# A change to a kernel

A Trainium2 kernel in Tile. Each change is traced through the code before it is run; then its result is given, and at the end why.

## The inputs

From the reference program:

~~~python
D_MODEL = 2048
BATCH = 1
SEQ = 512
DEPTH = 1
GMLP_WIDTH = 1024
GMLP_GROUPS = 8
GMLP_GROUP_DIM = GMLP_WIDTH // GMLP_GROUPS
CHUNK = 128
ATTN_HEADS = 8
HEAD_DIM = 128
ATTN_WIDTH = ATTN_HEADS * HEAD_DIM
Q_LORA_RANK = 512
IDX_HEADS = 16
IDX_HEAD_DIM = 64
IDX_ROPE_DIM = 32
INDEX_TOPK = 256
QUERY_BLOCK = 128
ROPE_THETA = 10000.0
FFN_HIDDEN = -(-8 * D_MODEL // (3 * 256)) * 256
N_MOD = 6
NORM_EPS = 1e-6
COL_UV = 0
COL_QLAT = COL_UV + 2 * GMLP_WIDTH
COL_K = COL_QLAT + Q_LORA_RANK
COL_V = COL_K + ATTN_WIDTH
COL_KIDX = COL_V + ATTN_WIDTH
COL_IDXW = COL_KIDX + IDX_HEAD_DIM
COL_GATE = COL_IDXW + IDX_HEADS
IN_COLS = COL_GATE + 2 * D_MODEL
kernel_name = "hybrid_gmlp_dsa_gated_block"
_drawn_inputs = setup_inputs
def setup_inputs(seed: int = 0) -> dict:
    key = jax.random.key(seed)
    ks = iter(jax.random.split(key, 32))
    f32 = jnp.float32
    def nrm(shape, scale):
        return jax.random.normal(next(ks), shape, f32) * scale
    def gain(shape):
        return 1.0 + 0.1 * jax.random.normal(next(ks), shape, f32)
    L = DEPTH
    return {
        "x": nrm((BATCH, SEQ, D_MODEL), 1.0),
        "c": nrm((BATCH, D_MODEL), 1.0),
        "w_mod": nrm((L, D_MODEL, N_MOD * D_MODEL), 0.5 * D_MODEL ** -0.5),
        "b_mod": nrm((L, N_MOD * D_MODEL), 0.01),
        "g_pre_mix": gain((L, D_MODEL)),
        "g_post_mix": gain((L, D_MODEL)),
        "w_in": nrm((L, D_MODEL, IN_COLS), D_MODEL ** -0.5),
        "gmlp_ln_g": gain((L, GMLP_WIDTH)),
        "gmlp_ln_b": nrm((L, GMLP_WIDTH), 0.02),
        "gmlp_w_s": nrm((L, GMLP_GROUPS, CHUNK, CHUNK), CHUNK ** -0.5),
        "gmlp_b_s": gain((L, GMLP_GROUPS, CHUNK)),
        "q_lat_norm_g": gain((L, Q_LORA_RANK)),
        "w_q_up": nrm((L, Q_LORA_RANK, ATTN_WIDTH), Q_LORA_RANK ** -0.5),
        "w_qidx_up": nrm((L, Q_LORA_RANK, IDX_HEADS * IDX_HEAD_DIM), Q_LORA_RANK ** -0.5),
        "kidx_ln_g": gain((L, IDX_HEAD_DIM)),
        "kidx_ln_b": nrm((L, IDX_HEAD_DIM), 0.02),
        "w_proj_a": nrm((L, GMLP_WIDTH, D_MODEL), GMLP_WIDTH ** -0.5),
        "w_proj_b": nrm((L, ATTN_WIDTH, D_MODEL), ATTN_WIDTH ** -0.5),
        "w_out": nrm((L, D_MODEL, D_MODEL), D_MODEL ** -0.5),
        "g_pre_ffn": gain((L, D_MODEL)),
        "g_post_ffn": gain((L, D_MODEL)),
        "w_ffn_gate": nrm((L, D_MODEL, FFN_HIDDEN), D_MODEL ** -0.5),
        "w_ffn_up": nrm((L, D_MODEL, FFN_HIDDEN), D_MODEL ** -0.5),
        "w_ffn_down": nrm((L, FFN_HIDDEN, D_MODEL), FFN_HIDDEN ** -0.5),
    }
def setup_inputs(seed=0):
    import zlib
    import numpy as np
    out = dict(_drawn_inputs(seed))
    spreads = {}
    factors = {'b_mod': 3.15,
     'gmlp_ln_b': 21.95,
     'q_lat_norm_g': 2.831,
     'kidx_ln_g': 3.442,
     'kidx_ln_b': 8.0,
     'gmlp_ln_g': 2.705}
    for name, (base, spread) in spreads.items():
        noise = np.random.default_rng([zlib.crc32(name.encode()), seed]).standard_normal(out[name].shape)
        drawn = base * np.exp(spread * noise) if base else spread * noise
        out[name] = __import__('jax').numpy.asarray(drawn.astype(out[name].dtype))
    for name, factor in factors.items():
        out[name] = (out[name] * factor).astype(out[name].dtype)
    return out
~~~

## The kernel

This version passes the check below. Parts that the changes do not touch are left out, as marked.

~~~python
from contextlib import ExitStack
import numpy as np
import concourse.bass as bass
import concourse.tile as tile
from concourse import mybir
from concourse.masks import make_identity
F32 = mybir.dt.float32
F32R = mybir.dt.float32r
I32 = mybir.dt.int32
AF = mybir.ActivationFunctionType
ALU = mybir.AluOpType
AX = mybir.AxisListType
P = 128
S = 512
D = 2048
KD = D // P
FF = 5632
KF = FF // P
H = 8
HI = 16
HT = 256
EPS = 1e-6
FILL = -3.3e38
MARK = -3.4028e38
NEG = -1e30
DMA_AHEAD = 4
SPLIT_AHEAD = 2
FILL_UNITS = 5
KA = 5
PREP_RATE = 0.6
MODS_M = 20
LAST = 3
EV_SLACK = 0.0
PE_SLACK = 0.3
V_GPM, V_GOM, V_GPF, V_GOF, V_QG, V_LG, V_LB, N_VEC = 0, 16, 32, 48, 64, 68, 76, 84
class Side:
    def __init__(self, name, gen):
        self.name, self.gen, self.hold, self.ready, self.done = name, gen, 0, 0.0, False
        self.kind, self.arg = "ev", 0.0
        self.advance()
    def advance(self):
        try:
            self.kind, self.arg = next(self.gen)
        except StopIteration:
            self.done = True
class Step:
    def __init__(self, src, mm, n=1024, dur=5.2, post=None, pre=None, cost=0.0):
        self.src, self.mm, self.n, self.dur, self.post, self.pre, self.cost = src, mm, n, dur, post, pre, cost
def build(tc, a, out):
    nc = tc.nc
    with ExitStack() as ctx:
        ctx.enter_context(tc.manual_schedule())
        body(ctx, tc, nc, a, out)
def body(ctx, tc, nc, a, out):
    PSUM = bass.MemoryType.PSUM
    sy, gq = nc.sync, nc.gpsimd
    def tt(o, x, y, op):
        nc.vector.tensor_tensor(out=o, in0=x, in1=y, op=op)
    def ts(o, x, s1, op0, s2=None, op1=None):
        kw = {} if op1 is None else {"op1": op1}
        nc.vector.tensor_scalar(out=o, in0=x, scalar1=s1, scalar2=s2, op0=op0, **kw)
    def stt(o, x, s, y, op0, op1, **kw):
        nc.vector.scalar_tensor_tensor(out=o, in0=x, scalar=s, in1=y, op0=op0, op1=op1, **kw)
    def act(o, x, f, **kw):
        nc.scalar.activation(o, x, f, **kw)
    def f32(t):
        return t.bitcast(F32)
    def split(src, h, l):
        nc.scalar.copy(h, src)
        tt(l, src, f32(h), ALU.subtract)
    def pool(name, side="left", **kw):
        return tc.alloc_tile_pool(name=name, bufs=1, side=side, **kw)
    const = ctx.enter_context(tc.tile_pool(name="const", bufs=1))
    wp = ctx.enter_context(tc.tile_pool(name="wp", bufs=1))
    pp = ctx.enter_context(tc.tile_pool(name="pp", bufs=1, space=PSUM))
    drp = ctx.enter_context(tc.tile_pool(name="drp", bufs=1, space=bass.MemoryType.DRAM))
    def ps_mm(name="ps"):
        return pp.tile([P, 512], F32, name=name, tag="mm", bufs=4)
    def ps_aux(name="pa"):
        return pp.tile([P, 512], F32, name=name, tag="aux", bufs=4)
    def banks(name):
        return [ps_mm(name) if i < 4 else ps_aux(name) for i in range(8)]
    plan = []
# ... lines 84 to 86 left out
    def start(name, gen):
        side.append(Side(name, gen))
        side[-1].ready = max(now["ve"], now["pe"]) + 1.0
        side.sort(key=lambda s: s.name in ("mods", "index"))
# ... lines 91 to 106 left out
    def fetch(i):
        raw = wp.tile([P, 1024], F32, name="wraw", tag="wraw", bufs=3)
        sy.dma_start(raw[:, :plan[i].n], plan[i].src)
        loaded[i] = raw
    def load(i):
        pump()
        if not stream and i < len(plan) and i not in loaded:
            fetch(i)
    stream, used = [], {"row": 0}
    def pump():
        while stream:
            what, i = stream[0]
            if what == "w":
                if i >= 3 and i - 3 not in parts:
                    return
                fetch(i)
            else:
                if len(mods.raw) >= used["row"] + 3:
                    return
                mods.load(i)
            stream.pop(0)
    def divide(i):
        if i < len(plan) and i not in parts:
            while i not in loaded:
                load(i)
            st, raw = plan[i], loaded[i]
            h = wp.tile([P, 1024], F32R, name="wh", tag="wh", bufs=3)
            l = wp.tile([P, 1024], F32R, name="wl", tag="wl", bufs=3)
            split(raw[:, :st.n], h[:, :st.n], l[:, :st.n])
            parts[i] = (h, l)
    def ahead():
        return DMA_AHEAD if prepared["n"] == KD else DMA_AHEAD - 1
    def run():
        post, pcost = None, 0.0
        for i, st in enumerate(plan):
            if post:
                post()
# ... lines 144 to 173 left out
        if post:
            post()
    def mm3(ps, wh, wl, xh, xl, first, last):
        nc.tensor.matmul(ps, wl, xh, start=first, stop=False)
        nc.tensor.matmul(ps, wh, xh, start=False, stop=False)
        nc.tensor.matmul(ps, wh, xl, start=False, stop=last)
    def nat3(ps, xh, xl, wh, wl, first, last):
        nc.tensor.matmul(ps, xl, wh, start=first, stop=False)
        nc.tensor.matmul(ps, xh, wh, start=False, stop=False)
        nc.tensor.matmul(ps, xh, wl, start=False, stop=last)
    ident = const.tile([P, P], F32, name="ident")
    make_identity(nc, ident)
    ones = const.tile([P, P], F32, name="ones")
    nc.vector.memset(ones, 1.0)
    eps = const.tile([P, 1], F32, name="eps")
    nc.vector.memset(eps, EPS)
    vec = const.tile([P, N_VEC], F32, name="vec")
    bmod = const.tile([P, 96], F32, name="bmod")
    macc = const.tile([P, 2, 96], F32, name="macc")
    mod = const.tile([P, 96], F32, name="mod")
    gsm = const.tile([P, KD], F32, name="gsm")
    gsf = const.tile([P, KD], F32, name="gsf")
    gg = const.tile([P, 32], F32, name="gg")
    q_d = drp.tile([H, P, S], F32, name="q_d")
    k_d = drp.tile([H, P, S], F32, name="k_d")
    kn_d = drp.tile([8, P, 512], F32, name="kn_d")
    v_d = drp.tile([H, P, 4, P], F32, name="v_d")
    qi_d = drp.tile([3, 4, P, 512], F32R, name="qi_d")
    x1_d = drp.tile([4, P, D], F32, name="x1_d")
    gg_d = drp.tile([32, P], F32, name="gg_d")
    xpool = pool("xpool")
    Xh = xpool.tile([P, 2, KD, HT], F32R, name="Xh")
    Xl = xpool.tile([P, 2, KD, HT], F32R, name="Xl")
    def two(t):
        return t.rearrange("p (a t) -> p a t", a=2)
    def xm(t, k):
        return t[:, :, k, :]
    def xs(t, k, tok):
        return t[:, tok // 2, k, (tok % 2) * P:(tok % 2) * P + P]
    def rstd_cols(acc, nt):
        pc = ps_aux("pc")
        for t in range(nt):
            nc.tensor.matmul(pc[:, t:t + 1], acc[:, t * P:(t + 1) * P], ones[:, 0:1], start=True, stop=True)
        return pc
    def rstd_of(pc, nt, n, pl):
        r = pl.tile([P, 4], F32, name="rs", tag="rs", bufs=1)
        act(r[:, :nt], pc[:, :nt], AF.Sqrt, bias=eps[:, 0:1], scale=1.0 / n)
        nc.vector.reciprocal(out=r[:, :nt], in_=r[:, :nt])
        return r
    def row_of(r, nt):
        pb = ps_aux("pb")
        for t in range(nt):
            nc.tensor.matmul(pb[:, t * P:(t + 1) * P], r[:, t:t + 1].to_broadcast([P, P]), ident, start=True, stop=True)
        return pb
    def rstd_row(acc, nt, n, pl):
        return row_of(rstd_of(rstd_cols(acc, nt), nt, n, pl), nt)
    class Mods:
        def __init__(self, name, side_, queue, bufs):
            self.pool, self.queue, self.bufs = pool(name, side_), queue, bufs
            self.cb = self.pool.tile([P, D], F32, name="cb")
            self.raw = {}
        def load(self, i):
            self.raw[i] = []
            for hf in range(2):
                w = self.pool.tile([P, 1024], F32, name="modw", tag="modw", bufs=self.bufs)
                self.queue.dma_start(w, a["w_mod"][i, :, hf * 1024:(hf + 1) * 1024])
                self.raw[i].append(w)
        def half(self, i, hf):
            w = self.raw[i][hf]
            stt(w, w, 1.0, self.cb[:, hf * 1024:(hf + 1) * 1024], ALU.mult, ALU.mult, accum_out=macc[:, hf, i:i + 1])
        def end(self, i):
            stt(mod[:, i:i + 1], macc[:, 0, i:i + 1], macc[:, 1, i:i + 1], bmod[:, i:i + 1], ALU.add, ALU.add)
        def gen(self, rows, cost=2.0):
            rows = list(rows)
            if rows:
                self.load(rows[0])
            for n, i in enumerate(rows):
                for hf in range(2):
                    yield "ev", cost
                    self.half(i, hf)
                self.end(i)
                if n + 1 < len(rows):
                    self.load(rows[n + 1])
    gp = pool("gp", "right")
    vg = gp.tile([P, 4, 1024], F32, name="vg")
    u = gp.tile([P, 8, S], F32, name="u")
    mods = Mods("mp", "left", sy, 6)
    stp = pool("stp")
    xt = [stp.tile([P, 4, S], F32, name=f"xt{g}") for g in range(4)]
    rx = stp.tile([P, S], F32, name="rx")
    def xk(k):
        return xt[k // 4][:, k % 4, :]
    def row(i):
        mods.half(i, 0)
        mods.half(i, 1)
        mods.end(i)
        used["row"] += 1
        pump()
    def begin():
        crow = vg[0:1, 0:2, :].rearrange("p a n -> p (a n)")
        sy.dma_start(crow, a["c"].rearrange("(o n) -> o n", o=1))
        for g in range(4):
            sy.dma_start(xt[g], a["xt"][g])
            if g == 1:
                sy.dma_start(bmod, a["b_mod"])
                sy.dma_start(vec, a["vec"])
        stream.extend([("r", 16), ("r", 0), ("w", 0)])
        n, f, i = 1, 0.0, 1
        while n < KD:
            f += 1.0 if i < KA else PREP_RATE
            while f >= 1.0 and n < KD:
                stream.extend([("r", 16 + n), ("r", n)])
                n, f = n + 1, f - 1.0
            stream.append(("w", i))
            i += 1
        pump()
        pcs = []
        for i in range(4):
            pcs.append(ps_mm("pc"))
            nc.tensor.matmul(pcs[i], ones[0:1, :], crow[:, i * 512:(i + 1) * 512], start=True, stop=True)
        sums = [u[:, 4, :], u[:, 5, :]]
        for k in range(KD):
            if k in (6, 10):
                for i in range(2):
                    i += (k - 6) // 2
                    nc.scalar.copy(mods.cb[:, i * 512:(i + 1) * 512], pcs[i])
            sq = sums[k] if k < 2 else stp.tile([P, S], F32, name="sq", tag="sq", bufs=3)
            act(sq, xk(k), AF.Square)
            if k >= 2:
                tt(sums[k % 2], sums[k % 2], sq, ALU.add)
        tt(sums[0], sums[0], sums[1], ALU.add)
        pc = rstd_cols(sums[0], 4)
        row(16)
        r = rstd_of(pc, 4, D, stp)
        row(0)
        pb = row_of(r, 4)
        tt(xk(0), xk(0), pb, ALU.mult)
        nc.scalar.copy(rx, pb)
    def prep(k):
        if k:
            row(k)
        stt(gsm[:, k:k + 1], mod[:, 16 + k:17 + k], 1.0, vec[:, V_GPM + k:V_GPM + k + 1], ALU.add, ALU.mult)
        act(xk(k), xk(k), AF.Identity, bias=mod[:, k:k + 1], scale=gsm[:, k:k + 1])
        nc.scalar.copy(xm(Xh, k), two(xk(k)))
        if k and k + 1 < KD:
            mods.half(17 + k, 0)
        tt(xm(Xl, k), two(xk(k)), f32(xm(Xh, k)), ALU.subtract)
        if k == 0:
            divide(0)
            mods.half(17 + k, 0)
        if k + 1 < KD:
            mods.half(17 + k, 1)
            mods.end(17 + k)
            used["row"] += 1
            pump()
            tt(xk(k + 1), xk(k + 1), rx, ALU.mult)
    cur = {}
    def natural8(w, key, ks, first, last, post=None, pre=None):
        for k in ks:
            def mm(h, l, k=k):
                if k == first:
                    cur[key] = banks(key)
                for c in range(2):
                    for t in range(4):
                        nat3(cur[key][c * 4 + t], xs(Xh, k, t), xs(Xl, k, t), h[:, c * 512:(c + 1) * 512],
                             l[:, c * 512:(c + 1) * 512], k == first, k == last)
            plan.append(Step(a[w][k], mm, post=post if k == last else None,
                             pre=(lambda k=k: pre(k)) if pre else None))
    def feats8(w, key, ks, first, last, post=None, pre=None):
        for k in ks:
            def mm(h, l, k=k):
                if k == first:
                    cur[key] = banks(key)
                for m in range(8):
                    mm3(two(cur[key][m]), h[:, m * P:(m + 1) * P], l[:, m * P:(m + 1) * P], xm(Xh, k), xm(Xl, k),
                        k == first, k == last)
            plan.append(Step(a[w][k], mm, post=post if k == last else None,
                             pre=(lambda k=k: pre(k)) if pre else None))
    def natural4(src, key, nk, lhs, toks, done, pre=None):
        for kk in range(nk // 2):
            def mm(h, l, kk=kk):
                if kk == 0:
                    cur[key] = {t: ps_mm(key) for t in toks}
                for j in range(2):
                    k = 2 * kk + j
                    for t in toks:
                        xh, xl = lhs(k, t)
                        nat3(cur[key][t], xh, xl, h[:, j * 512:(j + 1) * 512], l[:, j * 512:(j + 1) * 512],
                             k == 0, k == nk - 1)
# ... lines 363 to 365 left out
    def ftile(src, ng, xh, xl, bank, done, m=P, n=S, pre=None):
        key = {}
        for g in range(ng):
            def mm(h, l, g=g):
                if g == 0:
                    key["ps"] = bank()
                o = two(key["ps"][:m]) if n == S else key["ps"][:m, :n]
                for j in range(8):
                    k = g * 8 + j
                    mm3(o, h[:, j * m:(j + 1) * m], l[:, j * m:(j + 1) * m], xh(k), xl(k), k == 0, k == ng * 8 - 1)
            plan.append(Step(src(g), mm, n=8 * m, dur=5.2 * n / S, pre=pre if g == 0 else None,
                             post=(lambda: done(key["ps"])) if g == ng - 1 else None))
    def hx(k):
        return xm(Xh, k)
    def lx(k):
        return xm(Xl, k)
    def xlhs(k, t):
        return xs(Xh, k, t), xs(Xl, k, t)
    def prep_by(n):
        while prepared["n"] < min(n, KD):
            prep(prepared["n"])
            prepared["n"] += 1
            if prepared["n"] == KD:
                start("mods", mods.gen(range(32, 32 + MODS_M)))
    def prep_rate(k, n):
        prepared["f"] += n
        while prepared["f"] >= 1.0:
            prepared["f"] -= 1.0
            prep_by(prepared["n"] + 1)
        prep_by(k + 2)
    def gv_half():
        for i in range(8):
            nc.scalar.copy(vg[:, i % 4, (i // 4) * 512:(i // 4) * 512 + 512], cur["gps"][i])
    def u_half():
        for i in range(8):
            nc.scalar.copy(u[:, i, :], cur["ups"][i])
    gw = {}
    def rope(pl, dst, src, heads, half, c, s):
        x1, x2 = src[:, :, 0:half], src[:, :, half:2 * half]
        tm = [pl.tile([P, 256], F32, name=f"rt{i}", tag=f"rt{i}", bufs=1) for i in range(4)]
        t1, t2, t3, t4 = [t[:, :heads * half].rearrange("p (h d) -> p h d", d=half) for t in tm]
        tt(t1, x2, s, ALU.mult)
        tt(t3, x1, c, ALU.mult)
        tt(t2, x1, s, ALU.mult)
        tt(t4, x2, c, ALU.mult)
        tt(dst[:, :, 0:half], t3, t1, ALU.subtract)
        tt(dst[:, :, half:2 * half], t4, t2, ALU.add)
    def tables(pl, *names):
        t = {}
        for n in names:
            t[n] = pl.tile([P, 4, 64 if n[3] == "q" else 16], F32, name=n)
            gq.dma_start(t[n], a[n])
        return t
    def rope_q(pl, tab, dst, src, t):
        rope(pl, dst.rearrange("p (h d) -> p h d", d=P), src.rearrange("p (h d) -> p h d", d=P), 4, 64,
             tab["cosq"][:, t:t + 1, :].to_broadcast([P, 4, 64]), tab["sinq"][:, t:t + 1, :].to_broadcast([P, 4, 64]))
    kx = {}
    def k_out():
# ... lines 424 to 427 left out
        for i in range(8):
            e.append(p.tile([P, 512], F32, name=f"kx{i}"))
# ... lines 430 to 433 left out
        def chain():
            for i in range(8):
                yield "ev", 2.2
                rope_q(p, tab, e[i], e[i], i % 4)
                gq.dma_start(kn_d[i], e[i])
        start("krope", chain())
        g = gw["p"] = pool("gw", "right")
        gw["bs"] = g.tile([P, 8, P], F32, name="bs")
        gw["ws"] = g.tile([P, 8, P], F32, name="ws")
        gw["trw"] = g.tile([P, P], F32, name="trw")
# ... lines 444 to 449 left out
    def gv_end():
# ... lines 451 to 454 left out
        def ln():
            yield "ev", 2.0
            mk = g.tile([P, P], I32, name="mk")
            zero = g.tile([P, P], F32, name="zero")
# ... lines 459 to 462 left out
            mv = g.tile([P, 4, 2], F32, name="gmv")
            for t in range(4):
                act(vg[:, t, :], vg[:, t, :], AF.Gelu_apprx_tanh)
                yield "ev", 1.4
                st = g.tile([P, 2, 6], F32, name="gst", tag="gst", bufs=2)
# ... lines 468 to 470 left out
            sd = g.tile([P, 4], F32, name="gsd")
            rs = g.tile([P, 4], F32, name="grs")
# ... lines 473 to 480 left out
    def u_end():
# ... lines 482 to 485 left out
        ya["h"] = ya["p"].tile([P, 8, S], F32R, name="ya_h")
        ya["l"] = ya["p"].tile([P, 8, S], F32R, name="ya_l")
# ... lines 488 to 490 left out
        def sv():
            act(u[:, 0, :], u[:, 0, :], AF.Gelu_apprx_tanh)
            for w in range(8):
# ... lines 494 to 503 left out
                t0 = g.tile([P, P], F32, name="t0", tag="t0", bufs=1)
                stt(t0, rw[:, :P], vec[:, V_LB + w:V_LB + w + 1], bs[:, w, :], ALU.mult, ALU.add)
                t1 = g.tile([P, 4, P], F32, name="t1", tag="t1", bufs=1)
# ... lines 507 to 515 left out
    def ql_start():
        ql["g0"] = pool("gap0")
        ql["mg"] = [ql["g0"].tile([P, S], F32, name=f"mg{j}") for j in range(3)]
        p = ql["p"] = pool("qlp")
        ql["h"] = p.tile([P, 4, S], F32R, name="qlh")
        ql["l"] = p.tile([P, 4, S], F32R, name="qll")
        tp = ql["tp"] = pool("qtp", "right")
        ql["ac"] = tp.tile([P, S], F32, name="qac")
        ql["raw"] = ql["mg"][:3] + [tp.tile([P, S], F32, name="qraw")]
    def ql_done(m):
        def done(ps):
            raw = ql["raw"][m]
            nc.scalar.copy(raw, ps)
            if m == 0:
                act(ql["ac"], raw, AF.Square)
            else:
                sq = ql["tp"].tile([P, S], F32, name="qsq", tag="qsq", bufs=1)
                act(sq, raw, AF.Square)
                tt(ql["ac"], ql["ac"], sq, ALU.add)
            if m == 3:
                start("qln", qln())
# ... lines 537 to 553 left out
    M = {}
    def m_start():
# ... lines 556 to 559 left out
        M["bias"] = [b.tile([P, P * (i + 1)], F32, name=f"bias{i}") for i in range(4)]
        kk = M["kkp"] = pool("kkp", "right")
        M["tri"] = kk.tile([P, P], F32, name="tri")
        M["idxw"] = kk.tile([P, 4, HI], F32, name="idxw")
        M["kk_h"] = kk.tile([P, S], F32R, name="kk_h")
        M["kk_l"] = kk.tile([P, S], F32R, name="kk_l")
        M["kip"] = pool("kip", "right")
        p = M["p"] = pool("kvp")
        for n in ("kidx_ln_g", "kidx_ln_b"):
            M[n] = p.tile([P, 64], F32, name=n)
# ... lines 570 to 572 left out
    def to_heads(dst_d, c, t, ps):
        o = M["p"].tile([P, 512], F32, name="kT", tag="kT", bufs=2)
        nc.scalar.copy(o, ps)
        gq.dma_start(dst_d[c * 4:(c + 1) * 4, :, t * P:(t + 1) * P].rearrange("h p t -> p h t"),
                     o.rearrange("p (h t) -> p h t", t=P))
    def ki_done(ps):
        kiT = ql["tp"].tile([P, S], F32, name="kiT", tag="qsq", bufs=1)[:80]
        nc.scalar.copy(kiT, ps[:80])
        def chain():
            while any(s.name in ("sv", "qln") and not s.done for s in side):
                yield "wait", 0.0
            yield "pe", 1
# ... lines 585 to 589 left out
            start("kt", kt_chain())
            yield "next", 0.0
            yield "ev", 3.5
            kv = kin.rearrange("p (t d) -> p t d", d=P)
            ts(M["idxw"], kv[:, :, 64:80], float(HI ** -0.5 * 64 ** -0.5), ALU.mult)
            mv = p.tile([P, 4, 2], F32, name="kmv")
            for t in range(4):
                st = p.tile([P, 6], F32, name="kst", tag="kst", bufs=2)
                nc.vector.bn_stats(out=st, in_=kv[:, t, 0:64])
                nc.vector.bn_aggr(out=mv[:, t, :], in_=st)
            sd = p.tile([P, 4], F32, name="ksd")
            rs = p.tile([P, 4], F32, name="krs")
            act(sd, mv[:, :, 1], AF.Sqrt, bias=eps[:, 0:1], scale=1.0)
            kn = M["kip"].tile([P, 4, 64], F32, name="kn")
            for t in range(4):
                ts(kn[:, t, :], kv[:, t, 0:64], mv[:, t, 0:1], ALU.subtract)
            nc.vector.reciprocal(out=rs, in_=sd)
            for t in range(4):
                stt(kn[:, t, :], kn[:, t, :], rs[:, t:t + 1], M["kidx_ln_g"], ALU.mult, ALU.mult)
            tt(kn, kn, M["kidx_ln_b"][:, None, :].to_broadcast([P, 4, 64]), ALU.add)
            yield "ev", 4.0
            rope(p, kn, kn, 4, 16, M["cosi"], M["sini"])
            h = M["kip"].tile([P, 4, 64], F32R, name="knh")
            nc.scalar.copy(h, kn)
            two_ = [M["kip"].tile([P, 4, 2, 64], F32, name=f"ks{i}") for i in range(2)]
            for i in range(2):
                nc.scalar.copy(two_[0][:, :, i, :], f32(h))
            tt(two_[1][:, :, 0, :], kn, f32(h), ALU.subtract)
            nc.vector.tensor_copy(two_[1][:, :, 1, :], two_[1][:, :, 0, :])
            yield "pe", 2
            pt = [ps_aux("kt") for _ in range(2)]
# ... lines 621 to 628 left out
        def kt_chain():
            x, p = {}, M["p"]
            def fetch(i):
                if i < 8:
                    x[i] = p.tile([P, 512], F32, name="kn", tag="kn", bufs=2)
                    gq.dma_start(x[i], kn_d[i])
            fetch(0)
            yield "next", 0.0
            yield "next", 0.0
            for i in range(8):
                fetch(i + 1)
                yield "next", 0.0
                yield "pe", 1
                pt = ps_aux("kt")
                for hh in range(4):
                    nc.tensor.transpose(pt[:, hh * P:(hh + 1) * P], x[i][:, hh * P:(hh + 1) * P], ident)
                yield "ev", 0.1
                to_heads(k_d, i // 4, i % 4, pt)
        start("ki", chain())
    ftile(lambda g: a["w_ki"][g], 2, hx, lx, ps_aux, ki_done, m=80)
    def evac(ps):
        if "p" not in M:
            drain("ki")
        out_ = {}
        for n, t in enumerate(ps):
            out_[t] = M["p"].tile([P, 512], F32, name="kev", tag="kev", bufs=4)
            nc.scalar.copy(out_[t], ps[t])
        return out_
    def rope_heads(dst_d, c, last=False):
        def done(ps):
# ... lines 659 to 661 left out
            def chain():
                for t0 in range(0, 4, 2):
                    rs = []
                    for t in range(t0, t0 + 2):
                        yield "ev", 2.2
                        x = p.tile([P, 512], F32, name="krope", tag="krope", bufs=3)
# ... lines 668 to 681 left out
    def v_done(c):
        def done(ps):
            for t, e in evac(ps).items():
                gq.dma_start(v_d[c * 4:(c + 1) * 4, :, t, :].rearrange("h p d -> p h d"),
                             e.rearrange("p (h d) -> p h d", d=P))
        return done
    def qi_done(c):
        def done(ps):
# ... lines 690 to 692 left out
            def chain():
                for t in ps:
# ... lines 695 to 699 left out
                    for g in range(2):
                        q = p.tile([P, 512], F32R, name="qs", tag="krope", bufs=3)
# ... lines 702 to 712 left out
                    for g in range(2):
                        o = p.tile([P, 512], F32R, name="qiT", tag="kT", bufs=2)
# ... lines 715 to 721 left out
    def qlhs(k, t):
        return ql["h"][:, k, t * P:(t + 1) * P], ql["l"][:, k, t * P:(t + 1) * P]
    def index():
        def me():
            return [s for s in side if s.name == "index"][0]
        while "ki" not in M:
            yield "wait", 0.0
        bias, tri = M["bias"], M["tri"]
        ix = M["ixp"] = pool("ixp", "right")
        nc.vector.tensor_copy(bias[0], tri)
        low = ix.tile([P, P], F32, name="low")
        ts(low, tri, FILL / NEG, ALU.mult)
        m8 = ix.tile([P, 4, 8], F32, name="m8")
        todo = [(i, c * 2 + g) for c in range(2) for i in (3, 2, 1) for g in range(2)]
        gran = {}
        def fetch(n):
            if n < len(todo) and n not in gran and f"qi{todo[n][1] // 2}" in M:
                i, g = todo[n]
                gran[n] = ix.tile([P, 512], F32R, name="qT", tag="qT", bufs=2)
                gq.dma_start(gran[n], qi_d[i - 1, g])
        for c in range(2):
# ... lines 743 to 747 left out
            for n, i in enumerate((3, 2, 1)):
                w, acc = P * (i + 1), bias[i]
                h = 0
                while h < 8:
# ... lines 752 to 763 left out
                    for q in pl:
                        rl = ix.tile([P, S], F32, name="rl", tag="rl", bufs=3)
# ... lines 766 to 783 left out
    def chunk(w, c, nk, lhs, toks, done, pre=None):
        natural4(lambda kk: a[w][c, kk], f"{w}{c}", nk, lhs, toks, done, pre)
    G = {}
    def g_start():
# ... lines 788 to 793 left out
        ql["mg"] += [G["gap"].tile([P, S], F32, name=f"mg{j}") for j in range(3, 14)]
        G["ybp"] = pool("ybp")
        G["yb"] = G["ybp"].tile([P, 8, S], F32, name="yb")
# ... lines 797 to 804 left out
        ql["mg"] += [g2.tile([P, S], F32, name=f"mg{j}") for j in range(14, KD)]
# ... lines 806 to 808 left out
    def attention():
        at = G["atp"] = pool("atp", "right")
        bias = M["bias"]
        units = [(h, pr) for h in range(H) for pr in ((0, 3), (1, 2))]
        hd, soft, trans, yps = {}, {}, {}, {}
        def fetch(h):
            if h < H:
                t = [at.tile([P, S], F32, name=n, tag=n, bufs=2) for n in ("qh", "kh", "vh")]
                gq.dma_start(t[0], q_d[h])
                gq.dma_start(t[1], k_d[h])
                gq.dma_start(t[2].rearrange("p (t d) -> p t d", d=P), v_d[h])
                hd[h] = t
        def parts_(pr):
            return [(pr[0], 0), (pr[1], P * (pr[0] + 1))]
        def values(n):
            h, pr = units[n]
            if pr[0] == 0:
                yps[h] = ps_mm("yp")
            pT, vh = trans.pop(n), hd[h][2]
            for i, o in parts_(pr):
                for w in range(i + 1):
                    nc.tensor.matmul(yps[h][:, i * P:(i + 1) * P], vh[:, w * P:(w + 1) * P],
                                     pT[:, o + w * P:o + (w + 1) * P], start=(w == 0), stop=(w == i))
# ... lines 832 to 834 left out
        for s in range(len(units) + 2):
# ... lines 836 to 857 left out
            if s < len(units):
                pr = units[s][1]
                sc = soft[s] = at.tile([P, 640], F32, name="sc", tag="sc", bufs=2)
                mx = at.tile([P, 2], F32, name="mx", tag="mx", bufs=2)
                sm = at.tile([P, 2], F32, name="sm", tag="sm", bufs=2)
# ... lines 863 to 871 left out
            if 1 <= s <= len(units):
                n = s - 1
                pT = trans[n] = at.tile([P, 640], F32, name="pT", tag="pT", bufs=2)
# ... lines 875 to 881 left out
    def gate(w, j, dst, pre=None):
        ftile(lambda g: a[w][j, g], 2, hx, lx, ps_mm, lambda ps: act(dst(), ps, AF.Tanh, scale=0.5), pre=pre)
    def project(w, j, dst, pre=None):
        def done(ps):
            stt(dst(), dst(), 1.0, ps, ALU.add, ALU.mult)
            if w == "w_proj_b":
                tt(ql["mg"][j], ql["mg"][j], dst(), ALU.add)
                merged(j)
        ftile(lambda g: a[w][j], 1, lambda k: two(ya["h"][:, k, :]), lambda k: two(ya["l"][:, k, :]), ps_mm, done,
              pre=pre)
    def gated_a(j):
        gate("w_ga", j, lambda j=j: ql["mg"][j])
        project("w_proj_a", j, lambda j=j: ql["mg"][j])
    gated_a(0)
    chunk("w_qi", 0, 4, qlhs, range(1, 4), qi_done(0))
# ... lines 897 to 902 left out
    for j in range(2, KD):
        gated_a(j)
    gb = {}
    def gb_of(j):
        def tile_():
            if j not in gb:
                gb[j] = G["gbp"].tile([P, S], F32, name="gb", tag="gb", bufs=4)
            return gb[j]
        return tile_
    def b_start():
        drain("after")
        for h in range(H):
            split(G["yb"][:, h, :], ya["h"][:, h, :], ya["l"][:, h, :])
        G["ybp"].release()
        G["gbp"] = pool("gbp")
    def merged(j):
        if j == KD - 4:
            start("merge", merge_all())
        elif j > KD - 4:
            split(two(ql["mg"][j]), xm(Xh, j), xm(Xl, j))
    def merge_all():
        for j in range(KD - 3):
            yield "ev", 0.7
            split(two(ql["mg"][j]), xm(Xh, j), xm(Xl, j))
    first = True
    for j in list(range(KD - 3, KD)) + list(range(KD - 3)):
        gate("w_gb", j, gb_of(j), pre=b_start if first else None)
        first = False
        if j < KD - 3:
            project("w_proj_b", j, gb_of(j))
    for j in range(KD - 3, KD):
        project("w_proj_b", j, gb_of(j))
    O = {}
    def o_start():
        drain("merge", "mods")
        G["mods"].pool.release()
        G["g2"].release()
        G["gbp"].release()
        G["gap"].release()
        ql["g0"].release()
        ya["p"].release()
        O["p"] = p = pool("op")
        O["fp"] = [pool("fp0", "right")]
        stt(gg[:, 0:16], mod[:, 32:48], 0.5, vec[:, V_GOM:V_GOM + 16], ALU.mult, ALU.mult)
        tt(gg[:, 16:32], mod[:, 80:96], vec[:, V_GOF:V_GOF + 16], ALU.mult)
        stt(gsf, mod[:, 64:80], 1.0, vec[:, V_GPF:V_GPF + 16], ALU.add, ALU.mult)
        O["row"] = p.tile([P, D], F32, name="ggrow")
        def rows():
            yield "pe", 1
            pg = ps_aux("pg")
            nc.tensor.transpose(pg[:32, :P], gg, ident)
            yield "ev", 0.1
            e = p.tile([32, P], F32, name="gge")
            nc.scalar.copy(e, pg[:32, :P])
            gq.dma_start(gg_d, e)
            gq.dma_start(O["row"], gg_d[0:16].rearrange("a b -> (a b)").partition_broadcast(P))
        start("rows", rows())
    def mix_start(hf):
        p = O["p"]
        O["mix", hf] = p.tile([P, 2, D], F32, name="mix", tag="mix", bufs=2)
        O["ssq", hf] = p.tile([P, 2, 4], F32, name="ssq", tag="ssq", bufs=2)
    def x_load(hf, i):
        if i == 0:
            drain("mix")
            O["x", hf] = O["p"].tile([P, 2, D], F32, name="xn", tag="xn", bufs=1)
        t, c = i // 4, (i % 4) * 512
        gq.dma_start(O["x", hf][:, t, c:c + 512], a["x"][hf * 2 + t, :, c:c + 512])
    def mix_done(hf, g):
        mix, ssq = O["mix", hf], O["ssq", hf]
        for t in range(2):
            for c in range(2):
                ps, o = O["ps"][t, c], g * 1024 + c * 512
                junk = O["p"].tile([P, 512], F32, name="junk", tag="junk", bufs=2)
                act(junk, ps, AF.Square, scale=0.5, accum_out=ssq[:, t, g * 2 + c:g * 2 + c + 1])
                tt(mix[:, t, o:o + 512], ps, O["row"][:, o:o + 512], ALU.mult)
        if g == 1:
            start("mix", mix_chain(hf))
    def sum_of(ssq, p):
        s = p.tile([P, 1], F32, name="rc", tag="rc", bufs=4)
        nc.vector.reduce_sum(out=s, in_=ssq, axis=AX.X)
        return s
    def root(s):
        act(s, s, AF.Sqrt, bias=eps[:, 0:1], scale=1.0 / D)
    def inv(s):
        nc.vector.reciprocal(out=s, in_=s)
    def mix_chain(hf):
        p, mix, ssq, xn = O["p"], O["mix", hf], O["ssq", hf], O["x", hf]
        ss2 = p.tile([P, 2, 2], F32, name="ss2", tag="ss2", bufs=2)
        def part(x, t, c):
            return x[:, t, c * 1024:(c + 1) * 1024]
        def add(t, c):
            stt(part(mix, t, c), part(mix, t, c), r[t], part(xn, t, c), ALU.mult, ALU.add)
        def square(t, c):
            junk = p.tile([P, 1024], F32, name="junk2", tag="junk2", bufs=1)
            act(junk, part(mix, t, c), AF.Square, accum_out=ss2[:, t, c:c + 1])
            gq.dma_start(x1_d[hf * 2 + t][:, c * 1024:(c + 1) * 1024], part(mix, t, c))
        def norm(t):
            for c in range(2):
                act(part(xn, t, c), part(mix, t, c), AF.Copy, scale=r2[t][:, 0:1])
# ... lines 1002 to 1034 left out
        for kk in range(0, KD, 4):
# ... lines 1036 to 1041 left out
            for j in range(4):
                yield "ev", 0.4
                k = kk + j
                h2 = p.tile([P, HT], F32, name="h2", tag="h2", bufs=2)
                act(h2, pt[j // 2][:, (j % 2) * HT:(j % 2) * HT + HT], AF.Identity, bias=mod[:, 48 + k:49 + k],
                    scale=gsf[:, k:k + 1])
                nc.scalar.copy(Xh[:, hf, k, :], h2)
                tt(Xl[:, hf, k, :], h2, f32(Xh[:, hf, k, :]), ALU.subtract)
    for hf in range(2):
        for g in range(2):
            for k in range(KD):
                def mm(h, l, hf=hf, g=g, k=k):
                    if k == 0:
                        O["ps"] = {(t, c): ps_mm("po") for t in range(2) for c in range(2)}
                    for t in range(2):
                        for c in range(2):
                            nat3(O["ps"][t, c], xs(Xh, k, hf * 2 + t), xs(Xl, k, hf * 2 + t),
                                 h[:, c * 512:(c + 1) * 512], l[:, c * 512:(c + 1) * 512], k == 0, k == KD - 1)
                def pre(hf=hf, g=g, k=k):
                    if hf == 0 and g == 0 and k == 0:
                        o_start()
                    if g == 0 and k == 8:
                        mix_start(hf)
                    if g == 1 and k < 8:
                        x_load(hf, k)
                plan.append(Step(a["w_out"][g, k], mm, dur=2.6, pre=pre,
                                 post=(lambda hf=hf, g=g: mix_done(hf, g)) if k == KD - 1 else None))
    hid = {}
    def hid_of(j):
        if j not in hid:
            hid[j] = O["fp"][-1].tile([P, S], F32, name=f"hid{j}")
        return hid[j]
    def unit(j, hf, pre=None):
        n, o = (S, 0) if hf is None else (HT, hf * HT)
        sg = {}
        def gate_done(ps):
            sg[0] = O["fp"][0].tile([P, S], F32, name="sg", tag="sg", bufs=2)
            act(sg[0][:, :n], ps[:, :n], AF.Silu)
        def up_done(ps):
            tt(hid_of(j)[:, o:o + n], sg[0][:, :n], ps[:, :n], ALU.mult)
        xh = hx if hf is None else lambda k: Xh[:, hf, k, :]
        xl = lx if hf is None else lambda k: Xl[:, hf, k, :]
        ftile(lambda g: a["w_ffn_gate"][j, g], 2, xh, xl, ps_mm, gate_done, n=n, pre=pre)
        ftile(lambda g: a["w_ffn_up"][j, g], 2, xh, xl, ps_mm, up_done, n=n)
    def f_start():
        drain("mix")
        O["p"].release()
        O["fp"].append(pool("fp1", "right"))
    for j in range(FILL_UNITS):
        unit(j, 0)
    for j in range(FILL_UNITS):
        unit(j, 1, f_start if j == 0 else None)
    for j in range(FILL_UNITS, KF):
        unit(j, None)
    E = {}
    def d_start():
        xpool.release()
        p = E["p"] = pool("dp")
        E["row"] = p.tile([P, D], F32, name="frow")
        gq.dma_start(E["row"], gg_d[16:32].rearrange("a b -> (a b)").partition_broadcast(P))
        E["f"] = p.tile([P, 4, 1024], F32, name="fo")
        E["x1"] = p.tile([P, 4, D], F32, name="x1")
        E["ssq"] = p.tile([P, 4, 4], F32, name="fssq")
    def d_split(k):
        hh = E["p"].tile([P, S], F32R, name="hh", tag="hh", bufs=3)
        hl = E["p"].tile([P, S], F32R, name="hl", tag="hl", bufs=3)
        split(hid[k], hh, hl)
        E[k] = hh, hl
    def f_of(t, g, c):
        return E["f"][:, t, c * 512:(c + 1) * 512] if g == 0 else hid[t * 2 + c]
    def d_evac(t, g):
        for c in range(2):
            ps = E["ps"][t, c]
            o = g * 1024 + c * 512
            junk = E["p"].tile([P, 512], F32, name="junk", tag="junk", bufs=2)
            act(junk, ps, AF.Square, accum_out=E["ssq"][:, t, g * 2 + c:g * 2 + c + 1])
            tt(f_of(t, g, c), ps, E["row"][:, o:o + 512], ALU.mult)
    def d_mm(t, k, h, l):
        hh, hl = E[k]
        for c in range(2):
            nat3(E["ps"][t, c], hh[:, t * P:(t + 1) * P], hl[:, t * P:(t + 1) * P], h[:, c * 512:(c + 1) * 512],
                 l[:, c * 512:(c + 1) * 512], k == 0, k == KF - 1)
    def d_end(t):
        d_evac(t, 1)
        r = sum_of(E["ssq"][:, t, :], E["p"])
        root(r)
        inv(r)
        f, o = E["f"][:, t, :], out[t]
        stt(f, f, r, E["x1"][:, t, :1024], ALU.mult, ALU.add)
        sy.dma_start(o[:, :1024], f)
        for c in range(2):
            f, n = f_of(t, 1, c), 1024 + c * 512
            stt(f, f, r, E["x1"][:, t, n:n + 512], ALU.mult, ALU.add)
            sy.dma_start(o[:, n:n + 512], f)
    for g in range(2):
        for k in range(KF):
            def mm(h, l, g=g, k=k):
                if k == 0:
                    b = banks("dn")
                    E["ps"] = {(t, c): b[t * 2 + c] for t in range(4) for c in range(2)}
                if g == 0 or k < KF - LAST:
                    for t in range(4):
                        d_mm(t, k, h, l)
                    return
                E["w", k] = h, l
                for t in range(4 if k == KF - 1 else 0):
                    for kk in range(KF - LAST, KF):
                        d_mm(t, kk, *E["w", kk])
                    d_end(t)
            def pre(g=g, k=k):
                if g == 0 and k == 0:
                    d_start()
                    d_split(0)
                    d_split(1)
                if k + 2 < KF:
                    d_split(k + 2)
                elif g == 0:
                    d_split(k + 2 - KF)
                if g == 1 and k == 4:
                    for t in range(4):
                        gq.dma_start(E["x1"][:, t, :], x1_d[t])
            def post(g=g):
                for t in range(4):
                    d_evac(t, 0)
            plan.append(Step(a["w_ffn_down"][g, k], mm, pre=pre, post=post if g == 0 and k == KF - 1 else None))
    begin()
    prep_by(1)
    run()
    E["p"].release()
    O["fp"][1].release()
    O["fp"][0].release()
def _rope(seq, dim):
    inv = (np.float32(1.0) / (np.float32(10000.0) ** (np.arange(0, dim, 2, dtype=np.float32) / np.float32(dim))))
    ang = np.arange(seq, dtype=np.float32)[:, None] * inv.astype(np.float32)[None, :]
    return np.cos(ang), np.sin(ang)
def _tiles(w, g=8, m=P):
    K, M = w.shape
    return w.reshape(K // (P * g), g, P, M // m, m).transpose(3, 0, 2, 1, 4).reshape(M // m, K // (P * g), P, g * m)
def _col(v, n):
    return np.asarray(v).reshape(n, P).T
# ... lines 1182 to 1221 left out
def program(shapes):
    import concourse.bacc as bacc
    nc = bacc.Bacc("TRN2", target_bir_lowering=False, num_devices=1)
    aps = {n: nc.dram_tensor(f"in_{n}_dram", s, F32, kind="ExternalInput").ap() for n, s in shapes.items()}
    out = nc.dram_tensor("out_0_dram", (4, P, D), F32, kind="ExternalOutput").ap()
    with tile.TileContext(nc) as tc:
        build(tc, aps, out)
    return nc
def kernel(**inputs):
    from concourse.bass_utils import run_bass_kernel_spmd
    arrays = layout(inputs)
    nc = program({n: v.shape for n, v in arrays.items()})
    r = run_bass_kernel_spmd(nc, [{f"in_{n}_dram": v for n, v in arrays.items()}], core_ids=[0])
    got = np.asarray(r.results[0]["out_0_dram"])
    return np.ascontiguousarray(got.reshape(1, S, D))
~~~

## The check

Each version is built for the chip and then run in the instruction-level simulator with its race detector on. The run must end, and the outputs must be finite and agree with the reference within bounds. A version can fail by a data race, a semaphore race, a deadlock, NaN or inf, wrong values, a read of memory that it has not written, or a refusal by the build. The simulator fills memory that was never written with NaN and refuses most reads of bytes that still belong to an earlier tile. Tile gives a tile its slot at its first write; tiles of one tag take their slots in the order in which the code first writes them, while other ready work may be reordered; a deadlock over slots is found when the kernel is built. The race detector takes semaphore waits and drains, with what follows from them, as order. Queue order serves between TensorE's matmuls and transposes, except in the row-tile case below; on another engine it does not order a compute instruction's write after an earlier compute instruction's read, whatever the distance. It also counts as data races, when nothing orders them, two engines on one PSUM bank and 32-partition quadrant, reads included; two matmuls from different row tiles of one tiling mode into one bank and quadrant; and two Pool instructions in which different Q7 cores both read or both write the same 16 partitions, the cores being counted from each operand's start partition. A wait on an engine's compute instruction covers its earlier compute instructions. Most reads of SBUF or PSUM bytes last written under another tensor's name are refused, padding included.

## Change 1, to the kernel above

~~~diff
--- before.py
+++ after.py
@@ -29,7 +29,7 @@
 KA = 5
 PREP_RATE = 0.6
 MODS_M = 20
-LAST = 3
+LAST = 6
 EV_SLACK = 0.0
 PE_SLACK = 0.3
 V_GPM, V_GOM, V_GPF, V_GOF, V_QG, V_LG, V_LB, N_VEC = 0, 16, 32, 48, 64, 68, 76, 84
@@ -130,8 +130,9 @@
             while i not in loaded:
                 load(i)
             st, raw = plan[i], loaded[i]
-            h = wp.tile([P, 1024], F32R, name="wh", tag="wh", bufs=3)
-            l = wp.tile([P, 1024], F32R, name="wl", tag="wl", bufs=3)
+            p, n = (wp, 3) if i < len(plan) - LAST + 3 else (E["p"], LAST - 3)
+            h = p.tile([P, 1024], F32R, name="wh", tag="wh", bufs=n)
+            l = p.tile([P, 1024], F32R, name="wl", tag="wl", bufs=n)
             split(raw[:, :st.n], h[:, :st.n], l[:, :st.n])
             parts[i] = (h, l)
     def ahead():
@@ -327,7 +328,7 @@
             used["row"] += 1
             pump()
             tt(xk(k + 1), xk(k + 1), rx, ALU.mult)
-    cur = {}
+    cur, E = {}, {}
     def natural8(w, key, ks, first, last, post=None, pre=None):
         for k in ks:
             def mm(h, l, k=k):
@@ -589,7 +590,7 @@
             p = M["p"]
             start("kt", kt_chain())
             yield "next", 0.0
-            yield "ev", 3.5
+            yield "ev", 2.2
             kv = kin.rearrange("p (t d) -> p t d", d=P)
             ts(M["idxw"], kv[:, :, 64:80], float(HI ** -0.5 * 64 ** -0.5), ALU.mult)
             mv = p.tile([P, 4, 2], F32, name="kmv")
@@ -603,12 +604,14 @@
             kn = M["kip"].tile([P, 4, 64], F32, name="kn")
             for t in range(4):
                 ts(kn[:, t, :], kv[:, t, 0:64], mv[:, t, 0:1], ALU.subtract)
+            yield "next", 1.4
             nc.vector.reciprocal(out=rs, in_=sd)
             for t in range(4):
                 stt(kn[:, t, :], kn[:, t, :], rs[:, t:t + 1], M["kidx_ln_g"], ALU.mult, ALU.mult)
             tt(kn, kn, M["kidx_ln_b"][:, None, :].to_broadcast([P, 4, 64]), ALU.add)
-            yield "ev", 4.0
+            yield "next", 1.0
             rope(p, kn, kn, 4, 16, M["cosi"], M["sini"])
+            yield "next", 1.0
             h = M["kip"].tile([P, 4, 64], F32R, name="knh")
             nc.scalar.copy(h, kn)
             two_ = [M["kip"].tile([P, 4, 2, 64], F32, name=f"ks{i}") for i in range(2)]
@@ -906,7 +909,7 @@
     def gb_of(j):
         def tile_():
             if j not in gb:
-                gb[j] = G["gbp"].tile([P, S], F32, name="gb", tag="gb", bufs=4)
+                gb[j] = G["gbp"].tile([P, S], F32, name="gb", tag="gb", bufs=6)
             return gb[j]
         return tile_
     def b_start():
@@ -916,21 +919,21 @@
         G["ybp"].release()
         G["gbp"] = pool("gbp")
     def merged(j):
-        if j == KD - 4:
+        if j == KD - 6:
             start("merge", merge_all())
-        elif j > KD - 4:
+        elif j > KD - 6:
             split(two(ql["mg"][j]), xm(Xh, j), xm(Xl, j))
     def merge_all():
-        for j in range(KD - 3):
+        for j in range(KD - 5):
             yield "ev", 0.7
             split(two(ql["mg"][j]), xm(Xh, j), xm(Xl, j))
     first = True
-    for j in list(range(KD - 3, KD)) + list(range(KD - 3)):
+    for j in list(range(KD - 5, KD)) + list(range(KD - 5)):
         gate("w_gb", j, gb_of(j), pre=b_start if first else None)
         first = False
-        if j < KD - 3:
+        if j < KD - 5:
             project("w_proj_b", j, gb_of(j))
-    for j in range(KD - 3, KD):
+    for j in range(KD - 5, KD):
         project("w_proj_b", j, gb_of(j))
     O = {}
     def o_start():
@@ -1062,8 +1065,8 @@
                         o_start()
                     if g == 0 and k == 8:
                         mix_start(hf)
-                    if g == 1 and k < 8:
-                        x_load(hf, k)
+                    if g == 1 and 4 <= k < 12:
+                        x_load(hf, k - 4)
                 plan.append(Step(a["w_out"][g, k], mm, dur=2.6, pre=pre,
                                  post=(lambda hf=hf, g=g: mix_done(hf, g)) if k == KD - 1 else None))
     hid = {}
@@ -1092,47 +1095,52 @@
     for j in range(FILL_UNITS):
         unit(j, 1, f_start if j == 0 else None)
     for j in range(FILL_UNITS, KF):
-        unit(j, None)
-    E = {}
+        unit(j, None, (lambda: d_split(0)) if j == KF - 1 else None)
     def d_start():
         xpool.release()
         p = E["p"] = pool("dp")
         E["row"] = p.tile([P, D], F32, name="frow")
         gq.dma_start(E["row"], gg_d[16:32].rearrange("a b -> (a b)").partition_broadcast(P))
         E["f"] = p.tile([P, 4, 1024], F32, name="fo")
-        E["x1"] = p.tile([P, 4, D], F32, name="x1")
         E["ssq"] = p.tile([P, 4, 4], F32, name="fssq")
+        E["sum"] = p.tile([P, 4], F32, name="fsum")
     def d_split(k):
-        hh = E["p"].tile([P, S], F32R, name="hh", tag="hh", bufs=3)
-        hl = E["p"].tile([P, S], F32R, name="hl", tag="hl", bufs=3)
+        p, n = (E["p"], 3) if "p" in E else (O["fp"][1], 1)
+        hh = p.tile([P, S], F32R, name="hh", tag="hh", bufs=n)
+        hl = p.tile([P, S], F32R, name="hl", tag="hl", bufs=n)
         split(hid[k], hh, hl)
         E[k] = hh, hl
     def f_of(t, g, c):
         return E["f"][:, t, c * 512:(c + 1) * 512] if g == 0 else hid[t * 2 + c]
-    def d_evac(t, g):
-        for c in range(2):
-            ps = E["ps"][t, c]
-            o = g * 1024 + c * 512
-            junk = E["p"].tile([P, 512], F32, name="junk", tag="junk", bufs=2)
-            act(junk, ps, AF.Square, accum_out=E["ssq"][:, t, g * 2 + c:g * 2 + c + 1])
-            tt(f_of(t, g, c), ps, E["row"][:, o:o + 512], ALU.mult)
-    def d_mm(t, k, h, l):
+    def x1_of(t, c):
+        return hid[8 + t * 4 + c]
+    def d_evac(t, g, c):
+        ps = E["ps"][t, c]
+        o = g * 1024 + c * 512
+        junk = E["p"].tile([P, 512], F32, name="junk", tag="junk", bufs=2)
+        act(junk, ps, AF.Square, accum_out=E["ssq"][:, t, g * 2 + c:g * 2 + c + 1])
+        tt(f_of(t, g, c), ps, E["row"][:, o:o + 512], ALU.mult)
+    def d_mm(t, c, k, h, l):
         hh, hl = E[k]
-        for c in range(2):
-            nat3(E["ps"][t, c], hh[:, t * P:(t + 1) * P], hl[:, t * P:(t + 1) * P], h[:, c * 512:(c + 1) * 512],
-                 l[:, c * 512:(c + 1) * 512], k == 0, k == KF - 1)
+        nat3(E["ps"][t, c], hh[:, t * P:(t + 1) * P], hl[:, t * P:(t + 1) * P], h[:, c * 512:(c + 1) * 512],
+             l[:, c * 512:(c + 1) * 512], k == 0, k == KF - 1)
+    def d_add(t, c, r):
+        f, o = f_of(t, c // 2, c % 2), c * 512
+        stt(f, f, r, x1_of(t, c), ALU.mult, ALU.add)
+        sy.dma_start(out[t][:, o:o + 512], f)
     def d_end(t):
-        d_evac(t, 1)
-        r = sum_of(E["ssq"][:, t, :], E["p"])
-        root(r)
+        r = E["p"].tile([P, 1], F32, name="rd", tag="rd", bufs=4)
+        act(r, E["ssq"][:, t, 3:4], AF.Sqrt, bias=E["sum"][:, t:t + 1], scale=1.0 / D)
+        for late in E.pop("late", ()):
+            d_add(*late)
         inv(r)
-        f, o = E["f"][:, t, :], out[t]
-        stt(f, f, r, E["x1"][:, t, :1024], ALU.mult, ALU.add)
-        sy.dma_start(o[:, :1024], f)
-        for c in range(2):
-            f, n = f_of(t, 1, c), 1024 + c * 512
-            stt(f, f, r, E["x1"][:, t, n:n + 512], ALU.mult, ALU.add)
-            sy.dma_start(o[:, n:n + 512], f)
+        for c in range(4 if t == 3 else 2):
+            d_add(t, c, r)
+        E["late"] = [(t, c, r) for c in range(2, 4)]
+    def d_sum(t):
+        s = E["sum"][:, t:t + 1]
+        nc.vector.reduce_sum(out=s, in_=E["ssq"][:, t, 0:3], axis=AX.X)
+        ts(s, s, 1.0 / D, ALU.mult, EPS, ALU.add)
     for g in range(2):
         for k in range(KF):
             def mm(h, l, g=g, k=k):
@@ -1141,28 +1149,33 @@
                     E["ps"] = {(t, c): b[t * 2 + c] for t in range(4) for c in range(2)}
                 if g == 0 or k < KF - LAST:
                     for t in range(4):
-                        d_mm(t, k, h, l)
+                        for c in range(2):
+                            d_mm(t, c, k, h, l)
                     return
                 E["w", k] = h, l
                 for t in range(4 if k == KF - 1 else 0):
-                    for kk in range(KF - LAST, KF):
-                        d_mm(t, kk, *E["w", kk])
+                    ks = range(KF - LAST, KF)
+                    for c, kk in [(c, kk) for c in range(2) for kk in ks] if t else [(c, kk) for kk in ks for c in range(2)]:
+                        d_mm(t, c, kk, *E["w", kk])
+                    d_evac(t, 1, 0)
+                    d_sum(t)
+                    d_evac(t, 1, 1)
                     d_end(t)
             def pre(g=g, k=k):
                 if g == 0 and k == 0:
                     d_start()
-                    d_split(0)
                     d_split(1)
                 if k + 2 < KF:
                     d_split(k + 2)
                 elif g == 0:
                     d_split(k + 2 - KF)
-                if g == 1 and k == 4:
-                    for t in range(4):
-                        gq.dma_start(E["x1"][:, t, :], x1_d[t])
+                if g == 1 and k in range(26, 30):
+                    for c in range(4):
+                        gq.dma_start(x1_of(k - 26, c), x1_d[k - 26][:, c * 512:(c + 1) * 512])
             def post(g=g):
                 for t in range(4):
-                    d_evac(t, 0)
+                    for c in range(2):
+                        d_evac(t, 0, c)
             plan.append(Step(a["w_ffn_down"][g, k], mm, pre=pre, post=post if g == 0 and k == KF - 1 else None))
     begin()
     prep_by(1)
~~~

### Trace

1. Hunks in order.
- `LAST` 3 to 6: the deferred tail of the g == 1 down projection covers k = 38..43 (KF = 5632/128 = 44).
- `divide`: the last 3 plan steps take `wh`/`wl` from `E["p"]`, bufs 3.
- `E` is defined earlier.
- `ki_done` chain: yield kinds and costs only.
- `gb` bufs 4 to 6; `merged` moves from KD-4 to KD-6, `merge_all` and the gate order from KD-3 to KD-5.
- `x_load` moves to k = 4..11.
- `d_split(0)` becomes the `pre` of unit KF-1, from `O["fp"][1]`, bufs 1.
- `d_start`: `x1` removed, `fsum` added.
- `x1_of` reuses `hid[8..23]`, loaded at g == 1, k = 26..29.
- `d_evac` and `d_mm` work per (t, c); new `d_sum`, `d_add`, `rd`, `late`.
- `hh`/`hl` in `E["p"]` keep bufs 3.

2. `run`, `drain` and parts of `ki_done` and `mix_chain` are left out, so the exact placement of `pre` and `divide` relative to `mm` is unseen.

3. Weight slots. Let L = len(plan); step L-1 is g == 1, k = 43. The condition `i < len(plan) - LAST + 3` is i < L-3. So k = 38, 39, 40 use `wp` (3 slots) and k = 41, 42, 43 use `E["p"]` (`LAST - 3` = 3 slots). Are six pairs live at once? Yes, `E["w", kk]` for 38..43, in 3 + 3 slots. Pair 38 needs the slot of pair 35, whose readers are the ordinary matmuls of k = 35. `E["p"]` exists from g == 0, k == 0, long before. `wraw` is freed by `split`, whose `wh`/`wl` slots do not wait on the tail. The weight side has six slots for six tiles.

4. `hh`/`hl` slots. The tail runs `d_mm(t, c, kk, *E["w", kk])`, and `d_mm` begins `hh, hl = E[k]`. So the activations E[38..43] are read in the tail as well. They come from `p, n = (E["p"], 3) if "p" in E else (O["fp"][1], 1)`; after `d_start`, "p" is in E, so tag `hh` has 3 slots. The splits for g == 1 in order:
- g == 0, k = 42, 43: `d_split(k + 2 - KF)` gives E[0], E[1].
- g == 1, k = 0..41: `d_split(k + 2)` gives E[2]..E[43].
- g == 1, k = 42, 43: none.

Readers: E[k] for k < 38 is read in step k. For k = 38..42, `mm` only stores `E["w", k]`, since `range(4 if k == KF - 1 else 0)` is empty. E[38..43] are all read in step 43.

5. Slot rotation by hand, naming by A the slot of E[38].
- E[38] (pre k = 36) follows E[35], read in step 35: slot A.
- E[39] (pre k = 37) follows E[36]: slot B.
- E[40] (pre k = 38) follows E[37], read in step 37: slot C.
- E[41] (pre k = 39) needs a slot. A, B and C hold E[38], E[39], E[40].

With LAST = 3 the tail held E[41], E[42], E[43], exactly 3, which agrees with `bufs=3` of the passing code.

6. When is E[38] released? After all its readers, which include `d_mm(t, c, 38, ...)` for t = 0..3. Could these run before any use of E[41]? For t = 0 the order is `(c, kk) for kk in ks for c`: kk = 38, 39, 40, then 41, which reads E[41]. The reads of E[38] for t = 1, 2, 3 are written later, after `d_end(0)`. The build is under `tc.manual_schedule()`, and the Trainium skill page "TensorE: Matmul & The Clock Gate" states that matmuls start and end in program order. In written order the cycle is:
- the `nc.scalar.copy(h, src)` of split 41 waits for the release of E[38], E[39] or E[40];
- each release waits for the t = 3 matmuls;
- those sit behind the t = 0, kk = 41 matmuls, which wait for split 41.

7. Could reordering of ready work break the cycle? It would need all kk = 38 matmuls of t = 1..3 hoisted ahead of t = 0, kk = 41. The banks `E["ps"][t, c]` are distinct, so data dependencies alone do not forbid it. The code writes token-major order under a manual schedule, whose purpose by name is to hold the written order. The count of six live tiles against three slots stands for that order, and the statement of the check places a deadlock over slots at build time.

8. `d_split(0)` early. At j = 43, `E` is empty (`cur, E = {}, {}`), so `O["fp"][1]` is used, opened by `f_start`. `hid[0]` was written in both halves by the fill units. The growth is 2 x 512 x 4 = 4096 bytes per partition while `xpool` (2 x 32 KiB) is still live; the total cannot be formed. The g == 1 E[0] comes from `E["p"]` and overwrites the dictionary entry after step g == 0, k = 0 was traced.

9. `hid` reuse for x1. `x1_of(t, c)` is `hid[8 + 4t + c]`, 8..23. The last read of `hid[j]` is `d_split(j)` at g == 1, k = j-2, at most k = 21. The DMAs come at k = 26..29 on the same tile, so Tile records write after read. `f_of` uses `hid[0..7]`, disjoint. Source `x1_d[t][:, c*512:...]` is [128, 512] fp32, matching. `E["p"]` loses 32 KiB and gains 6 x 4 KiB = 24 KiB.

10. Final norm. `ssq[:, t, 0:2]` is written in the g == 0 `post`; column 2 by `d_evac(t, 1, 0)` before `d_sum`; column 3 by `d_evac(t, 1, 1)` before `d_end`. `s` = (s0+s1+s2)/D + EPS, and `Sqrt(s3/D + s)` equals the old root. `late` for t = 0, 1, 2 is flushed in the next `d_end` with that token's already inverted `r`; `rd` has 4 slots for 4 tokens; t = 3 adds all four columns. The start and stop flags stay `k == 0` and `k == KF - 1`, with kk ascending per bank.

11. Gates. Order 11..15, then 0..10. Five tiles are held plus the current one: 6 = `bufs=6`. `merge_all` starts at j = 10 = KD-6, after gate 10, the last reader of the old `Xh`; it covers 0..10, and 11..15 split in `merged`. `gbp` grows 4096 bytes, opened after `ybp` frees 16 KiB.

12. `x_load` still starts with i = 0 (k = 4), which drains "mix" and allocates `xn`; i = 7 falls at k = 11, before `mix_done` at k = 15. The `ki` yields use the existing kind "next" and leave the data order in the chain unchanged.

13. Weighing. Weights, norm, gates and x1 reuse close. Space in `fp1` and `gbp` is open but small. The one fault traced through is tag `hh`/`hl`: six tiles live in the tail against three slots, met at split 41. The forecast is a slot deadlock found at build.

Verdict before the run: it deadlocks (chance of passing: 4 in 100).

### Result

The version deadlocked.

~~~text
DeadlockException: Deadlock detected!
Tile hh_19128 (needed by I-19130, InstTensorCopy from kernel.py::69) is waiting for a slot of tag 'hh' (without tag= or offset=, a tile's tag is its name) of pool 'dp' (bufs=3); all of that tag's slots are held by hh_19050, hh_19084, hh_19118.
If the tiles on a line above must be live at the same time, raise bufs= for their tag or give some of them another tag.
  line 1246, in kernel: nc = program({n: v.shape for n, v in arrays.items()})
  line 1240, in program: with tile.TileContext(nc) as tc:
~~~

## Trying a fix

Steps 4 to 6 found it. In the message, `hh_19128` is the split for E[41]; the holders `hh_19050`, `hh_19084` and `hh_19118` are E[38], E[39] and E[40], filling tag `hh` of `dp` at `bufs=3`. The tail needs six pairs.

~~~diff
--- before.py
+++ after.py
@@ -1106,7 +1106,11 @@
         E["sum"] = p.tile([P, 4], F32, name="fsum")
     def d_split(k):
-        p, n = (E["p"], 3) if "p" in E else (O["fp"][1], 1)
-        hh = p.tile([P, S], F32R, name="hh", tag="hh", bufs=n)
-        hl = p.tile([P, S], F32R, name="hl", tag="hl", bufs=n)
+        p, n, th, tl = E.get("p"), LAST - 2, "hh", "hl"
+        if k == KF - LAST:
+            p, n, th, tl = O["fp"][0], 2, "sg", "sg"
+        elif k == KF - LAST + 1 or p is None:
+            p, n = O["fp"][1], 1
+        hh = p.tile([P, S], F32R, name="hh", tag=th, bufs=n)
+        hl = p.tile([P, S], F32R, name="hl", tag=tl, bufs=n)
         split(hid[k], hh, hl)
         E[k] = hh, hl
~~~

E[38] takes the two idle `sg` slots, E[39] the idle `fp1` pair, and E[40] to E[43] four pairs in `dp`: six in all. Space grows by 4096 bytes. The printed pools then total about 208224 bytes per partition against about 212800; six pairs in `dp` would total about 216416. Earlier uses of the borrowed slots end before the tail. The risks are a left-out pool and a fault hidden behind the deadlock. Chance of passing: 85 in 100.

The patched version passed the check.

The run confirms that the six pairs of the tail find slots and that the pools, those left out included, fit; the patched version was not run on a chip. The patch cures the fault and keeps `LAST = 6`. It gives up the private use of the `sg` slots and of the `fp1` pair, which the splits for E[38] and E[39] now also take when g == 0. The byte totals in the forecast count printed pools only, and the run measured none of them. Six pairs in `dp` were not tried.

## Why change 1 failed

The rule comes from the message: tiles of one tag that must be live at the same time need as many slots.

Before the change, `LAST = 3` equalled the `bufs=3` of tags `hh` and `hl`, and that protected these lines. The change gave the weights `LAST - 3` more slots, but left the activations that `d_mm` reads beside them at three.

On a chip. The build stops while the instructions are being ordered, so no program exists and nothing reaches a chip.

The trace in hindsight. Steps 4 to 6 decided it and hold.

Step 7 rested partly on a guess from the name `tc.manual_schedule()`; the result settles that reordering did not break the cycle. Step 5 placed `pre` relative to `mm`, and step 12 accepted the kind "next", both depending on the left-out `run`. Step 1 says that only yield kinds and costs change in the `ki_done` chain; the diff also adds two yields there, which has no part in the deadlock.

The space doubts of steps 8 and 11 (`fp1`, `gbp`) concern pools that the patched version keeps at the same size, so they fit. The six weight slots of step 3 also passed at `LAST = 6`. The `dp` pool of step 9 fits with one more pair of activations than it counted.

To carry over. When a change lengthens a deferred tail of matmuls, list every tagged tile that the deferred calls read, both operands included. Compare the number live at once with that tag's `bufs`.
